# A change to a kernel

A Trainium2 kernel in Tile. Each change is traced through the code before it is run; then its result is given, and at the end why.

## The inputs

From the reference program:

~~~python
D_MODEL = 1024
BATCH = 1
SEQ = 1024
DEPTH = 1
N_HEADS_A = 4
HEAD_QK = 64
HEAD_V = 2 * HEAD_QK
ATTN_WIDTH = N_HEADS_A * HEAD_V
Q_BLOCK = 128
CONV_WIDTH = 512
CONV_KERNEL = 31
Q_COLS = N_HEADS_A * 2 * HEAD_QK
K_COLS = N_HEADS_A * 2 * HEAD_QK
V_COLS = ATTN_WIDTH
GLU_COLS = 2 * CONV_WIDTH
GATE_COLS = 2 * D_MODEL
IN_COLS = Q_COLS + K_COLS + V_COLS + GLU_COLS + GATE_COLS
D_FF = ((8 * D_MODEL + 3 * 256 - 1) // (3 * 256)) * 256
N_BUCKETS = 32
MAX_EXACT = 16
MAX_DISTANCE = 128
EPS = 1e-6
NEG_INF = -1e30
kernel_name = 'hybrid_diffattn_conformer_adaln_block'
_first_inputs = setup_inputs
_narrow_inputs = setup_inputs
~~~

The reference program's inputs, by name, type and shape:

~~~text
x: float32 [1, 1024, 1024]
c: float32 [1, 1024]
w_ada: float32 [1, 1024, 6144]
b_ada: float32 [1, 6144]
norm1_g: float32 [1, 1024]
norm2_g: float32 [1, 1024]
final_g: float32 [1024]
w_in: float32 [1, 1024, 4608]
lambda_q1: float32 [1, 64]
lambda_k1: float32 [1, 64]
lambda_q2: float32 [1, 64]
lambda_k2: float32 [1, 64]
rel_bias: float32 [32, 4]
attn_sub_g: float32 [1, 128]
w_o_attn: float32 [1, 512, 1024]
conv_w: float32 [1, 31, 512]
conv_b: float32 [1, 512]
conv_ln_g: float32 [1, 512]
conv_ln_b: float32 [1, 512]
w_o_conv: float32 [1, 512, 1024]
b_o_conv: float32 [1, 1024]
w_out: float32 [1, 1024, 1024]
w_ffn_in: float32 [1, 1024, 5632]
w_ffn_out: float32 [1, 2816, 1024]
~~~

## The kernel

This version passes the check below.

~~~python
import math
from contextlib import ExitStack
import concourse.bass as bass
import concourse.tile as tile
from concourse import mybir
from concourse.masks import make_identity
from concourse._compat import with_exitstack
F32 = mybir.dt.float32
F32R = mybir.dt.float32r
AF = mybir.ActivationFunctionType
ALU = mybir.AluOpType
AX = mybir.AxisListType
P = 128
S = 1024
D = 1024
KD = D // P
H = 4
DQ = 64
CONV = 31
NCV = 4
DFF = 2816
NFF = DFF // P
EPS = 1e-6
LAM_INIT = 0.8 - 0.6 * math.exp(0.0)
N_BUCKETS = 32
HB = 512
NSLOT = 32
NXS = 8
E2A = 500
NAD = 5
NCA = 1
AO = 1
CN = 7
AP = 7000
AW = 0
AA = 2
AG = 1
CVB = 512
A_MAX = 2.0 ** 64 * (1.0 - 2.0 ** -24)
SQ_MAX = 2.0 ** 118 * (1.0 - 2.0 ** -20)
O_BADA = 0
O_N1G = 48
O_N2G = 56
O_FG = 64
O_CB = 72
O_LNG = 76
O_LNB = 80
O_BOC = 84
O_SUBG = 92
O_CW = 93
N_VEC = O_CW + NCV * CONV
@with_exitstack
def tile_hybrid_block(ctx: ExitStack, tc: tile.TileContext, xT, vecs, cvec, lamv, relb, bsel, bmask, jrev,
                      w_ada, w_v, w_in, w_oa, w_oc, w_out, w_fi, w_fo, outT):
    nc = tc.nc
    V, A, T, G = nc.vector, nc.scalar, nc.tensor, nc.gpsimd
    const = ctx.enter_context(tc.tile_pool(name="const", bufs=1))
    wp = ctx.enter_context(tc.tile_pool(name="wp", bufs=2))
    tp = ctx.enter_context(tc.tile_pool(name="tp", bufs=4))
    sp = ctx.enter_context(tc.tile_pool(name="sp", bufs=NSLOT))
    dp = ctx.enter_context(tc.tile_pool(name="dp", bufs=1, space=bass.MemoryType.DRAM))
    def slot(name, dt=F32):
        return sp.tile([P, S], dt, tag="s4", name=name)
    def t2(name, dt=F32):
        return tp.tile([P, HB], dt, tag="t2", name=name)
    def table(name, after):
        with tc.issue_after(after.ins):
            return A.preload_act_table_set(name)
    def ln_exp_table(after):
        return table("natural_log_exp_and_others", after)
    def hf_sl(hf):
        return slice(hf * HB, (hf + 1) * HB)
    def split_hi(dst, src, scale=1.0):
        return A.activation(dst, src, AF.Copy, scale=scale)
    def split(hi, lo, src):
        split_hi(hi, src)
        V.tensor_tensor(out=lo, in0=src, in1=hi.bitcast(F32), op=ALU.subtract)
    def load_w(src, n, name):
        raw = wp.tile([P, D], F32, tag="wraw", name=f"wr_{name}")
        hi = wp.tile([P, D], F32R, tag="whi", name=f"wh_{name}")
        lo = wp.tile([P, D], F32R, tag="wlo", name=f"wl_{name}")
        nc.sync.dma_start(raw[:, :n], src)
        split(hi[:, :n], lo[:, :n], raw[:, :n])
        return hi, lo
    def mm3(out, sh, sl, mh, ml, start, stop):
        T.matmul(out, sh, mh, start=start, stop=False)
        T.matmul(out, sh, ml, start=False, stop=False)
        T.matmul(out, sl, mh, start=False, stop=stop)
    def gemm_half(ps, w, acts, hf):
        n = len(acts)
        for k, (ah, al) in enumerate(acts):
            ks = slice(k * P, (k + 1) * P)
            mm3(ps, w[0][:, ks], w[1][:, ks], ah[:, hf_sl(hf)], al[:, hf_sl(hf)], k == 0, k == n - 1)
    def sum_squares(st, m, src, n=KD):
        sq = t2("sq")
        last = A.activation(sq, src, AF.Square)
        if m == 0:
            sum_squares.acc = sq
        elif m < n - 1:
            V.tensor_tensor(out=sum_squares.acc, in0=sum_squares.acc, in1=sq, op=ALU.add)
        if m >= n - 2:
            T.matmul(st, ones, sq if m == n - 1 else sum_squares.acc, start=(m == n - 2), stop=(m == n - 1))
        return last
    def rstd_from(pss, scale, after=None):
        if after is not None:
            table("natural_log", after)
        rs = []
        for ps in pss:
            r = t2("rstd")
            rs.append(r)
            lns = A.activation(r, ps, AF.Ln, bias=eps, scale=scale)
        with tc.issue_after(lns.ins):
            for r in rs:
                A.activation(r, r, AF.Exp, scale=-0.5)
        return rs
    def col(g, k):
        return cols[:, g * KD + k:g * KD + k + 1]
    def ada_sum(g, k, ch):
        i = g * KD + k
        part = tp.tile([P, 1], F32, tag="part", name="part", bufs=4)
        for j, (acc, init) in enumerate(((col(g, k), bada[:, i:i + 1]), (part, 0.0))):
            js = hf_sl(j)
            V.tensor_tensor_reduce(out=ch[:, js], in0=ch[:, js], in1=crow[:, js], scale=1.0, scalar=init,
                                   op0=ALU.mult, op1=ALU.add, accum_out=acc)
        if g in (1, 4):
            og = (O_N1G if g == 1 else O_N2G) + k
            V.scalar_tensor_tensor(out=col(g, k), in0=col(g, k), scalar=part, in1=vec[:, og:og + 1], op0=ALU.add,
                                   op1=ALU.mult)
        else:
            V.tensor_tensor(out=col(g, k), in0=col(g, k), in1=part, op=ALU.add)
    ada_todo = [(g, k) for g in (2, 4, 3, 5) for k in range(KD)]
    def ada_step(pool, bufs):
        if ada_todo:
            g, k = ada_todo.pop(0)
            prio = tc.cur_priority
            tc.cur_priority = prio + AP
            ch = pool.tile([P, D], F32, tag="ada1", name="ada1", bufs=bufs)
            nc.sync.dma_start(ch, w_ada[g, k])
            ada_sum(g, k, ch)
            tc.cur_priority = prio
    def conv_fill(p):
        prio = tc.cur_priority
        tc.cur_priority = prio + 6000
        cv.append(slot(f"cv{p}"))
        cw = O_CW + p * CONV
        for a in range(0, S, CVB):
            out = cv[p]
            V.tensor_scalar(out=out[:, a:a + CVB], in0=u[p][:, a:a + CVB], scalar1=vec[:, cw + CONV - 1:cw + CONV],
                            scalar2=vec[:, O_CB + p:O_CB + p + 1], op0=ALU.mult, op1=ALU.add)
            for s in range(1, CONV):
                lo = max(a, s)
                V.scalar_tensor_tensor(out=out[:, lo:a + CVB], in0=u[p][:, lo - s:a + CVB - s],
                                       scalar=vec[:, cw + CONV - 1 - s:cw + CONV - s], in1=out[:, lo:a + CVB],
                                       op0=ALU.mult, op1=ALU.add)
        tc.cur_priority = prio
    vec = const.tile([P, N_VEC], F32, name="vec")
    nc.sync.dma_start(vec, vecs)
    ident = const.tile([P, P], F32, name="ident")
    ones = const.tile([P, P], F32, name="ones")
    G.memset(ones, 1.0)
    make_identity(nc, ident)
    eps = const.tile([P, 1], F32, name="eps")
    G.memset(eps, EPS)
    eps64 = const.tile([P, 1], F32, name="eps64")
    G.memset(eps64, EPS * 2.0 ** -64)
    heps = const.tile([P, 1], F32, name="heps")
    G.memset(heps, EPS * 2.0 ** -3)
    crow = const.tile([P, D], F32, name="crow")
    nc.sync.dma_start(crow, cvec.partition_broadcast(P))
    silu_c = A.activation(crow, crow, AF.Silu)
    ln_exp_table(silu_c)
    bada = const.tile([P, 6 * KD], F32, name="bada")
    V.tensor_copy(bada, vec[:, O_BADA:O_BADA + 6 * KD])
    for g in (1, 4):
        V.tensor_scalar(out=bada[:, g * KD:(g + 1) * KD], in0=bada[:, g * KD:(g + 1) * KD], scalar1=1.0, scalar2=None,
                        op0=ALU.add)
    cols = const.tile([P, 6 * KD], F32, name="cols")
    hhi = [slot(f"hhi{k}", F32R) for k in range(KD)]
    hlo = [slot(f"hlo{k}", F32R) for k in range(KD)]
    hacts = list(zip(hhi, hlo))
    vf = []
    aT = []
    u = []
    cv = []
    with tc.tile_pool(name="psS", bufs=2, space=bass.MemoryType.PSUM) as psS, \
            tc.tile_pool(name="psG", bufs=2, space=bass.MemoryType.PSUM) as psG, \
            tc.tile_pool(name="psT", bufs=2, space=bass.MemoryType.PSUM) as psT:
        def bankT(name):
            return psT.tile([P, HB], F32, tag="T", name=name)
        def bankG(name):
            return psG.tile([P, HB], F32, tag="G", name=name)
        def rms_stat(get):
            ps = bankT("stat")
            for k in range(KD):
                sq = t2("sq")
                A.activation(sq, get(k), AF.Square)
                T.matmul(ps, ones, sq, start=(k == 0), stop=(k == KD - 1))
            return rstd_from([ps], 1.0 / D)[0]
        def make_h(k, hf, xf, rstd, eng):
            hs = hf_sl(hf)
            eng.tensor_tensor(out=xf, in0=xf, in1=rstd, op=ALU.mult)
            A.activation(xf, xf, AF.Identity, bias=col(0, k), scale=col(1, k))
            split(hhi[k][:, hs], hlo[k][:, hs], xf)
        def qk_tiles(h):
            return ([slot(f"qp{h}{j}", F32R) for j in range(2)], [slot(f"kd{h}{j}", F32R) for j in range(2)],
                    slot(f"kl{h}", F32R))
        def rows(j):
            return slice(j * DQ, (j + 1) * DQ)
        def evac_q(ps, qk, hf):
            hs = hf_sl(hf)
            for j in range(2):
                q = qk[0][j]
                split_hi(q[rows(j), hs], ps[rows(j)], -0.125)
                V.scalar_tensor_tensor(out=q[rows(1 - j), hs], in0=ps[rows(j)], scalar=-0.125,
                                       in1=q.bitcast(F32)[rows(j), hs], op0=ALU.mult, op1=ALU.subtract)
        def evac_k(ps, qk, hf):
            hs = hf_sl(hf)
            for j in range(2):
                kd = qk[1][j]
                split_hi(kd[rows(j), hs], ps[rows(j)])
                split_hi(kd[rows(1 - j), hs], ps[rows(j)])
                V.tensor_tensor(out=qk[2][rows(j), hs], in0=ps[rows(j)], in1=kd.bitcast(F32)[rows(j), hs],
                                op=ALU.subtract)
        def evac_v(ps, t):
            for h in range(H):
                split_hi(vf[h][:, t * P:(t + 1) * P], ps[:, h * P:(h + 1) * P])
        with tc.tile_pool(name="st", bufs=2) as st:
            def xtile(k, hf):
                t = st.tile([P, HB], F32, tag="xs", name=f"xs{k}", bufs=8)
                nc.sync.dma_start(t, xT[k][:, hf_sl(hf)])
                return t
            def ada_load():
                k = len(adas)
                adas.append([])
                for g in range(2):
                    ch = st.tile([P, D], F32, tag="ada", name="adac", bufs=NAD)
                    nc.sync.dma_start(ch, w_ada[g, k])
                    adas[k].append(ch)
            def wv_load():
                k = len(wvh)
                wl = slot(f"wvl{k}", F32R)
                wh = slot(f"wvh{k}", F32R)
                wr = wp.tile([P, D], F32, tag="wraw", name="wvr")
                nc.sync.dma_start(wr.rearrange("p (a n) -> p a n", a=2), w_v[k:k + 2].rearrange("a p n -> p a n"))
                split(wh, wl, wr)
                wvh.extend([wh[:, 0:HB], wh[:, HB:S]])
                wvl.extend([wl[:, 0:HB], wl[:, HB:S]])
            warm = bankT("warm")
            for _ in range(20):
                T.matmul(warm[:, 0:P], ones, ones, start=True, stop=True)
            adas, wvh, wvl = [], [], []
            ada_load()
            xs = [xtile(k, 0) for k in range(KD)]
            wv_load()
            ada_load()
            ada_load()
            qk = qk_tiles(0)
            rstd0 = rms_stat(lambda k: xs[k])
            xs1 = []
            wqk = []
            for k in range(KD):
                for g in range(2):
                    ada_sum(g, k, adas[k][g])
                make_h(k, 0, xs[k], rstd0, G)
                if k == 0:
                    vps = [psS.tile([P, S], F32, tag="S", name="vacc") for _ in range(2)]
                    wqk = [load_w(w_in[j * H], D, f"qk0{j}") for j in range(2)]
                    gps = [bankG("g0q"), bankG("g0k")]
                ks = slice(k * P, (k + 1) * P)
                for t in range(4):
                    tcs = slice(t * P, (t + 1) * P)
                    mm3(vps[t // 2][:, hf_sl(t % 2)], hhi[k][:, tcs], hlo[k][:, tcs], wvh[k], wvl[k],
                        k == 0, k == KD - 1)
                for j, w in enumerate(wqk):
                    mm3(gps[j], w[0][:, ks], w[1][:, ks], hhi[k][:, 0:HB], hlo[k][:, 0:HB], k == 0, k == KD - 1)
                if k % 2 == 1 and k < KD - 1:
                    wv_load()
                if k + 3 < KD:
                    ada_load()
                xs1.append(xtile(k, 1))
            vf.extend(slot(f"vf{h}") for h in range(H))
            rstd1 = rms_stat(lambda k: xs1[k])
            for t in range(4):
                evac_v(vps[t // 2][:, hf_sl(t % 2)], t)
            evac_q(gps[0], qk, 0)
            evac_k(gps[1], qk, 0)
            for k in range(KD):
                make_h(k, 1, xs1[k], rstd1, V)
            gps = [bankG("g1q"), bankG("g1k")]
            vps = [psS.tile([P, S], F32, tag="S", name="vacc") for _ in range(2)]
            for k in range(KD):
                ks = slice(k * P, (k + 1) * P)
                for j, w in enumerate(wqk):
                    mm3(gps[j], w[0][:, ks], w[1][:, ks], hhi[k][:, HB:S], hlo[k][:, HB:S], k == 0, k == KD - 1)
                for t in range(4, 8):
                    tcs = slice(t * P, (t + 1) * P)
                    mm3(vps[t // 2 - 2][:, hf_sl(t % 2)], hhi[k][:, tcs], hlo[k][:, tcs], wvh[k], wvl[k],
                        k == 0, k == KD - 1)
            evac_q(gps[0], qk, 1)
            evac_k(gps[1], qk, 1)
            for t in range(4, 8):
                evac_v(vps[t // 2 - 2][:, hf_sl(t % 2)], t)
        ax = ctx.enter_context(ExitStack())
        wt = ax.enter_context(tc.tile_pool(name="wt", bufs=8))
        Bw = wt.tile([P, H, 2 * P], F32, name="Bw", tag="Bw", bufs=1)
        nlam = const.tile([P, 1], F32, name="nlam")
        g08 = const.tile([P, 1], F32, name="g08")
        lt = t2("lt")[:, 0:4 * DQ].rearrange("p (a n) -> p a n", a=4)
        nc.sync.dma_start(lt, lamv.partition_broadcast(P))
        le = tp.tile([P, 2], F32, tag="le", name="le", bufs=1)
        for j in range(2):
            V.tensor_tensor(out=lt[:, 2 * j, :], in0=lt[:, 2 * j, :], in1=lt[:, 2 * j + 1, :], op=ALU.mult)
            V.tensor_reduce(out=le[:, j:j + 1], in_=lt[:, 2 * j, :], axis=AX.X, op=ALU.add)
        A.activation(le, le, AF.Exp)
        V.tensor_tensor(out=nlam, in0=le[:, 0:1], in1=le[:, 1:2], op=ALU.subtract)
        V.tensor_scalar(out=nlam, in0=nlam, scalar1=LAM_INIT, scalar2=-1.0, op0=ALU.add, op1=ALU.mult)
        V.tensor_scalar(out=g08, in0=vec[:, O_SUBG:O_SUBG + 1], scalar1=(1.0 - LAM_INIT) * 2.0 ** -32, scalar2=None,
                        op0=ALU.mult)
        rb = tp.tile([N_BUCKETS, H], F32, tag="rb", name="rb", bufs=1)
        nc.sync.dma_start(rb, relb)
        bs = t2("bs")
        nc.sync.dma_start(bs[:N_BUCKETS, 0:384], bsel)
        bm = t2("bm")
        nc.sync.dma_start(bm[:H, 0:384], bmask)
        bps = bankT("bps")
        T.matmul(bps[:H, 0:384], rb, bs[:N_BUCKETS, 0:384], start=True, stop=True)
        V.tensor_tensor(out=bm[:H, 0:384], in0=bps[:H, 0:384], in1=bm[:H, 0:384], op=ALU.add)
        brow = dp.tile([H, 384], F32, name="brow")
        nc.sync.dma_start(brow, bm[:H, 0:384])
        jr = t2("jr")
        nc.sync.dma_start(jr[:, 0:P], jrev)
        for hp in range(0, H, 2):
            hk = t2("hk")
            for j in range(2):
                r0 = brow[hp + j:hp + j + 1, 0:256]
                nc.sync.dma_start(hk[:, j * 2 * P:(j + 1) * 2 * P],
                                  bass.AP(tensor=r0.tensor, offset=r0.offset, ap=[[1, P], [1, 2 * P]]))
            hps = bankT("hps")
            T.matmul(hps, jr[:, 0:P], hk, start=True, stop=True)
            V.tensor_copy(Bw[:, hp:hp + 2, :].rearrange("p a n -> p (a n)"), hps)
        def gemm_qk(h):
            qk = qk_tiles(h)
            for j, ev in ((1, evac_k), (0, evac_q)):
                w = load_w(w_in[j * H + h], D, f"qk{h}{j}")
                for hf in range(2):
                    ps = bankG("gqk")
                    gemm_half(ps, w, hacts, hf)
                    ev(ps, qk, hf)
            return qk
        def softmax_block(h, i, qk):
            n = (i + 1) * P
            qs = slice(i * P, (i + 1) * P)
            mn = tp.tile([P, 4], F32, tag="mn", name="mn", bufs=4)
            ls = tp.tile([P, 2], F32, tag="ls", name="ls", bufs=4)
            w0 = max(0, i - 1) * P
            bw = Bw[:, h, :] if i >= 1 else Bw[:, h, P:2 * P]
            def scores(j, ps):
                q, kd, kl = qk[0][j], qk[1][j], qk[2]
                for c0 in range(0, n, HB):
                    cs = slice(c0, min(n, c0 + HB))
                    T.matmul(ps[:, cs], q[:, qs], kd[:, cs], start=True, stop=False)
                    T.matmul(ps[:, cs], q[rows(j), qs], kl[rows(j), cs], start=False, stop=True)
            def softmax(j, ps, e):
                init = mn[:, 2 + j:3 + j] if i >= 2 else 3.0e38
                V.tensor_tensor_reduce(out=ps[:, w0:n], in0=ps[:, w0:n], in1=bw, scale=1.0, scalar=init,
                                       op0=ALU.add, op1=ALU.min, accum_out=mn[:, j:j + 1])
                return A.activation(e[:, :n], ps[:, :n], AF.Exp, bias=mn[:, j:j + 1], scale=-1.0,
                                    accum_out=ls[:, j:j + 1])
            if n <= HB:
                pt = psS.tile([P, S], F32, tag="S", name="sc")
                et = wt.tile([P, S], F32, tag="e", name="e", bufs=4)
                pss = [pt[:, hf_sl(j)] for j in range(2)]
                es = [et[:, hf_sl(j)] for j in range(2)]
                for j in range(2):
                    scores(j, pss[j])
                if i >= 2:
                    V.tensor_reduce(out=mn[:, 2:4], in_=pt.rearrange("p (j n) -> p j n", j=2)[:, :, 0:w0], axis=AX.X,
                                    op=ALU.min)
                for j in range(2):
                    last = softmax(j, pss[j], es[j])
            else:
                es = []
                for j in range(2):
                    ps = psS.tile([P, S], F32, tag="S", name="sc")
                    scores(j, ps)
                    V.tensor_reduce(out=mn[:, 2 + j:3 + j], in_=ps[:, 0:w0], axis=AX.X, op=ALU.min)
                    e = wt.tile([P, S], F32, tag="e", name="e", bufs=4)
                    last = softmax(j, ps, e)
                    es.append(e)
            V.reciprocal(ls, ls)
            if n >= E2A:
                V.tensor_tensor(out=ls[:, 1:2], in0=ls[:, 1:2], in1=nlam, op=ALU.mult)
                last = A.activation(es[1][:, :n], es[1][:, :n], AF.Copy, scale=ls[:, 1:2])
            else:
                V.tensor_scalar(out=es[1][:, :n], in0=es[1][:, :n], scalar1=ls[:, 1:2], scalar2=nlam, op0=ALU.mult,
                                op1=ALU.mult)
            V.scalar_tensor_tensor(out=es[0][:, :n], in0=es[0][:, :n], scalar=ls[:, 0:1], in1=es[1][:, :n],
                                   op0=ALU.mult, op1=ALU.add)
            return es[0], last
        def av_pair(h, jp, ws, vh, vl):
            tiles = []
            for t in range(jp + 1):
                last = t == jp
                wps = bankT("wps")
                for kb in (2 * t, 2 * t + 1):
                    for qi in range(2):
                        if kb > 2 * jp + qi:
                            continue
                        c0 = (kb - 2 * t) * 2 * P + qi * P
                        if last and kb == 2 * jp + 1:
                            c0 = 2 * P
                        T.transpose(wps[:, c0:c0 + P], ws[qi][:, kb * P:(kb + 1) * P], ident)
                n = 3 * P if last else 4 * P
                th = wt.tile([P, HB], F32R, tag="wt", name="wth")
                tl = wt.tile([P, HB], F32R, tag="wt", name="wtl")
                split(th[:, :n], tl[:, :n], wps[:, :n])
                tiles.append((th, tl))
            av = bankT("av")
            nkb = 2 * jp + 2
            for kb in range(nkb):
                th, tl = tiles[kb // 2]
                ks = slice(kb * P, (kb + 1) * P)
                if kb == nkb - 1:
                    o, cs = av[:, P:2 * P], slice(2 * P, 3 * P)
                else:
                    o, cs = av[:, 0:2 * P], slice((kb % 2) * 2 * P, (kb % 2) * 2 * P + 2 * P)
                mm3(o, vh[:, ks], vl[:, ks], th[:, cs], tl[:, cs], kb == 0, kb == nkb - 1)
            V.tensor_scalar(out=aT[h][:, jp * 2 * P:(jp + 1) * 2 * P], in0=av[:, 0:2 * P], scalar1=A_MAX, scalar2=-A_MAX,
                            op0=ALU.min, op1=ALU.max)
        def a_norm(h, hf):
            hs = hf_sl(hf)
            af = aT[h][:, hs]
            sq = t2("asq")
            A.activation(sq, af, AF.Square, scale=2.0 ** -5)
            ps = bankT("astat")
            T.matmul(ps, ones, sq, start=True, stop=True)
            sc = 2.0 ** (10 - 7 - 64)
            r = t2("arstd")
            A.activation(r, ps, AF.Ln, bias=eps64, scale=sc)
            A.activation(r, r, AF.Exp, scale=-0.5)
            last = A.activation(sq, r, AF.Square)
            V.scalar_tensor_tensor(out=sq, in0=ps, scalar=heps, in1=sq, op0=ALU.add, op1=ALU.mult)
            A.activation(sq, sq, AF.Copy, bias=1.5, scale=-0.5 * sc)
            V.tensor_tensor(out=r, in0=r, in1=sq, op=ALU.mult)
            V.scalar_tensor_tensor(out=r, in0=ps, scalar=SQ_MAX, in1=r, op0=ALU.is_lt, op1=ALU.mult)
            V.scalar_tensor_tensor(out=af, in0=af, scalar=g08, in1=r, op0=ALU.mult, op1=ALU.mult)
            return last
        def glu(p):
            ut = slot(f"u{p}")
            gt = slot(f"gt{p}")
            u.append(ut)
            for i, t in ((0, ut), (1, gt)):
                w = load_w(w_in[2 * H + NCV * i + p], D, f"gl{p}{i}")
                for hf in range(2):
                    ps = bankG("gl")
                    gemm_half(ps, w, hacts, hf)
                    A.activation(t[:, hf_sl(hf)], ps, AF.Copy)
            return gt
        for h in range(H):
            aT.append(slot(f"a{h}"))
            vh = slot(f"vh{h}", F32R)
            vl = slot(f"vl{h}", F32R)
            split(vh, vl, vf[h])
            for jp in range(3, -1, -1):
                ws = [softmax_block(h, 2 * jp + qi, qk) for qi in range(2)]
                av_pair(h, jp, [w for w, _ in ws], vh, vl)
                if AA >= 4 or AA > jp:
                    ada_step(wt, 1)
                if jp == 2:
                    a_norm(h, 1)
                elif jp == 0:
                    last = a_norm(h, 0)
            gt = glu(h)
            with tc.issue_after(last.ins):
                sig = A.activation(gt, gt, AF.Sigmoid)
            if h < H - 1:
                ln_exp_table(sig)
            V.tensor_tensor(out=u[h], in0=u[h], in1=gt, op=ALU.mult)
            if h < NCA:
                conv_fill(h)
            if h < H - 1:
                qk = gemm_qk(h + 1)
        ax.close()
    with tc.tile_pool(name="ps2", bufs=6, space=bass.MemoryType.PSUM) as ps2, \
            tc.tile_pool(name="ps3", bufs=2, space=bass.MemoryType.PSUM) as ps3, \
            tc.tile_pool(name="sx", bufs=NXS) as sx:
        def xslot(name, dt=F32):
            return sx.tile([P, S], dt, tag="x4", name=name)
        def bank(name):
            return ps2.tile([P, HB], F32, tag="B", name=name)
        def bank3(name):
            return ps3.tile([P, HB], F32, tag="C", name=name)
        aacts = []
        for h in range(H):
            th = slot(f"ah{h}", F32R)
            tl = slot(f"al{h}", F32R)
            split(th, tl, aT[h])
            aacts.append((th, tl))
        for p in range(NCA, NCV):
            conv_fill(p)
        cacts = []
        def conv_norm():
            mus = []
            for hf in range(2):
                hs = hf_sl(hf)
                ps = bank3("mu")
                for p in range(NCV):
                    T.matmul(ps, ones, cv[p][:, hs], start=(p == 0), stop=(p == NCV - 1))
                mu = t2("mu")
                A.activation(mu, ps, AF.Copy, scale=1.0 / (NCV * P))
                mus.append(mu)
            pvs = []
            for hf in range(2):
                hs = hf_sl(hf)
                pv = bank3("var")
                for p in range(NCV):
                    cf = cv[p][:, hs]
                    V.tensor_tensor(out=cf, in0=cf, in1=mus[hf], op=ALU.subtract)
                    sq = t2("csq")
                    last = A.activation(sq, cf, AF.Square)
                    T.matmul(pv, ones, sq, start=(p == 0), stop=(p == NCV - 1))
                pvs.append(pv)
            rs = rstd_from(pvs, 1.0 / (NCV * P), last)
            for p in range(NCV):
                ch, cl = slot(f"cvh{p}", F32R), slot(f"cvl{p}", F32R)
                cacts.append((ch, cl))
                for hf in range(2):
                    cf = cv[p][:, hf_sl(hf)]
                    V.tensor_tensor(out=cf, in0=cf, in1=rs[hf], op=ALU.mult)
                A.activation(cv[p], cv[p], AF.Silu, bias=vec[:, O_LNB + p:O_LNB + p + 1],
                             scale=vec[:, O_LNG + p:O_LNG + p + 1])
                split(ch, cl, cv[p])
        GA = 2 * H + 2 * NCV
        y = []
        for m in range(KD):
            yf = xslot(f"y{m}")
            y.append(yf)
            wg = load_w(w_in[GA + m], D, f"ga{m}")
            for hf in range(2):
                ps = bank("ga")
                gemm_half(ps, wg, hacts, hf)
                A.activation(yf[:, hf_sl(hf)], ps, AF.Sigmoid)
            wo = load_w(w_oa[m], HB, f"oa{m}")
            for hf in range(2):
                ps = bank("oa")
                gemm_half(ps, wo, aacts, hf)
                V.tensor_tensor(out=yf[:, hf_sl(hf)], in0=ps, in1=yf[:, hf_sl(hf)], op=ALU.mult)
        sgcs = []
        for m in range(KD):
            if m == CN:
                conv_norm()
            wg = load_w(w_in[GA + KD + m], D, f"gc{m}")
            sg = slot(f"sgc{m}")
            sgcs.append(sg)
            for hf in range(2):
                ps = bank("gc")
                gemm_half(ps, wg, hacts, hf)
                A.activation(sg[:, hf_sl(hf)], ps, AF.Sigmoid)
                if AG:
                    ada_step(sx, 2)
        if CN == KD:
            conv_norm()
        yacts = []
        for m in range(KD):
            wo = load_w(w_oc[m], HB, f"oc{m}")
            yh = slot(f"yh{m}", F32R)
            yl = slot(f"yl{m}", F32R)
            yacts.append((yh, yl))
            if AO:
                ada_step(sx, 2)
            for hf in range(2):
                hs = hf_sl(hf)
                sg = sgcs[m][:, hs]
                ps = bank("oc")
                gemm_half(ps, wo, cacts, hf)
                V.scalar_tensor_tensor(out=sg, in0=ps, scalar=vec[:, O_BOC + m:O_BOC + m + 1],
                                       in1=sg, op0=ALU.add, op1=ALU.mult)
                V.tensor_tensor(out=sg, in0=y[m][:, hs], in1=sg, op=ALU.add)
                split(yh[:, hs], yl[:, hs], sg)
        x1 = [slot(f"x1_{m}") for m in range(KD)]
        h2hi = [slot(f"h2h{m}", F32R) for m in range(KD)]
        h2lo = [slot(f"h2l{m}", F32R) for m in range(KD)]
        for hf in range(2):
            hs = hf_sl(hf)
            st = bank3("st2")
            for m in range(KD):
                nc.sync.dma_start(x1[m][:, hs], xT[m][:, hs])
                w = load_w(w_out[m], D, f"wo{hf}{m}")
                if AW:
                    ada_step(sx, 2)
                ps = bank("wo")
                gemm_half(ps, w, yacts, hf)
                V.scalar_tensor_tensor(out=x1[m][:, hs], in0=ps, scalar=col(2, m), in1=x1[m][:, hs],
                                       op0=ALU.mult, op1=ALU.add)
                last = sum_squares(st, m, x1[m][:, hs])
            r = rstd_from([st], 1.0 / D, last)[0]
            for m in range(KD):
                lf = t2("h2f")
                V.tensor_tensor(out=lf, in0=x1[m][:, hs], in1=r, op=ALU.mult)
                A.activation(lf, lf, AF.Identity, bias=col(3, m), scale=col(4, m))
                split(h2hi[m][:, hs], h2lo[m][:, hs], lf)
        h2acts = [(h2hi[m], h2lo[m]) for m in range(KD)]
        GS = 4
        groups = [list(range(a, min(a + GS, NFF))) for a in range(0, NFF, GS)]
        for gi, grp in enumerate(groups):
            g_acts = []
            for f in grp:
                wg = load_w(w_fi[f], D, f"fg{f}")
                wu = load_w(w_fi[NFF + f], D, f"fu{f}")
                gh = slot(f"gh{f}", F32R)
                gl = slot(f"gl{f}", F32R)
                for hf in range(2):
                    hs = hf_sl(hf)
                    ada_step(sx, 2)
                    pg = bank("fg")
                    gemm_half(pg, wg, h2acts, hf)
                    sg = t2("fsg")
                    A.activation(sg, pg, AF.Silu)
                    pu = bank("fu")
                    gemm_half(pu, wu, h2acts, hf)
                    lf = t2("gf")
                    V.tensor_tensor(out=lf, in0=pu, in1=sg, op=ALU.mult)
                    split(gh[:, hs], gl[:, hs], lf)
                g_acts.append((gh, gl))
            n = len(grp)
            last = gi == len(groups) - 1
            if not last:
                for m in range(KD):
                    w = load_w(w_fo[m][:, grp[0] * P:(grp[0] + n) * P], n * P, f"fo{gi}{m}")
                    for hf in range(2):
                        hs = hf_sl(hf)
                        ps = bank("fo")
                        gemm_half(ps, w, g_acts, hf)
                        V.scalar_tensor_tensor(out=x1[m][:, hs], in0=ps, scalar=col(5, m), in1=x1[m][:, hs],
                                               op0=ALU.mult, op1=ALU.add)
            else:
                wl = []
                for q in range(0, KD, S // (n * P)):
                    nm = S // (n * P)
                    lo = slot("fol", F32R)
                    hi = slot("foh", F32R)
                    raw = wp.tile([P, D], F32, tag="wraw", name="for")
                    nc.sync.dma_start(raw.rearrange("p (m c) -> p m c", m=nm),
                                      w_fo[q:q + nm, :, grp[0] * P:(grp[0] + n) * P].rearrange("m p c -> p m c"))
                    split(hi, lo, raw)
                    for i in range(nm):
                        wl.append((hi[:, i * n * P:(i + 1) * n * P], lo[:, i * n * P:(i + 1) * n * P]))
                for hf in range(2):
                    hs = hf_sl(hf)
                    stf = bank3("stf")
                    for m in range(KD):
                        ps = bank("fo")
                        gemm_half(ps, wl[m], g_acts, hf)
                        V.scalar_tensor_tensor(out=x1[m][:, hs], in0=ps, scalar=col(5, m), in1=x1[m][:, hs],
                                               op0=ALU.mult, op1=ALU.add)
                        last_sq = sum_squares(stf, m, x1[m][:, hs])
                    r = rstd_from([stf], 1.0 / D, last_sq)[0]
                    for m in range(KD):
                        V.scalar_tensor_tensor(out=x1[m][:, hs], in0=x1[m][:, hs], scalar=vec[:, O_FG + m:O_FG + m + 1],
                                               in1=r, op0=ALU.mult, op1=ALU.mult)
                        nc.sync.dma_start(outT[m][:, hs], x1[m][:, hs])
def _bias_consts():
    import numpy as np
    j = np.arange(384)
    dist = 255 - j
    n = np.maximum(dist, 0)
    large = 16 + (np.log(np.maximum(n, 1).astype(np.float32) / np.float32(16))
                  / np.float32(math.log(128 / 16)) * np.float32(16)).astype(np.int32)
    bucket = np.where(n < 16, n, np.minimum(large, N_BUCKETS - 1))
    sel = np.zeros((N_BUCKETS, 384), np.float32)
    for i in range(384):
        if dist[i] >= 0:
            sel[bucket[i], i] -= 1.0
            sel[N_BUCKETS - 1, i] += 1.0
    mask = np.where(dist < 0, np.float32(1e30), np.float32(0.0)).astype(np.float32)
    return sel, np.ascontiguousarray(np.broadcast_to(mask, (H, 384)))
def kernel(x, c, w_ada, b_ada, norm1_g, norm2_g, final_g, w_in, lambda_q1, lambda_k1, lambda_q2, lambda_k2,
           rel_bias, attn_sub_g, w_o_attn, conv_w, conv_b, conv_ln_g, conv_ln_b, w_o_conv, b_o_conv,
           w_out, w_ffn_in, w_ffn_out):
    import numpy as np
    import concourse.bacc as bacc
    from concourse.bass_utils import run_bass_kernel_spmd
    def slabs(w):
        k, n = w.shape
        return np.ascontiguousarray(np.transpose(w.reshape(k // P, P, n // P, P), (2, 1, 0, 3))).reshape(n // P, P, k)
    def vcol(v):
        return np.transpose(np.reshape(v, (-1, P)))
    asn = np.asarray
    x, c, w_ada, w_in = asn(x), asn(c), asn(w_ada), asn(w_in)
    xT = np.ascontiguousarray(np.transpose(x[0])).reshape(KD, P, S)
    cw = np.transpose(asn(conv_w)[0].reshape(CONV, NCV, P), (2, 1, 0)).reshape(P, NCV * CONV)
    vecs = np.ascontiguousarray(np.concatenate(
        [vcol(asn(b_ada)[0]), vcol(asn(norm1_g)[0]), vcol(asn(norm2_g)[0]), vcol(asn(final_g)), vcol(asn(conv_b)[0]),
         vcol(asn(conv_ln_g)[0]), vcol(asn(conv_ln_b)[0]), vcol(asn(b_o_conv)[0]), vcol(asn(attn_sub_g)[0]),
         cw], axis=1))
    lamv = np.ascontiguousarray(np.concatenate(
        [asn(lambda_q1)[0], asn(lambda_k1)[0], asn(lambda_q2)[0], asn(lambda_k2)[0]])).reshape(4, DQ)
    sel, mask = _bias_consts()
    wada = np.ascontiguousarray(np.transpose(w_ada[0])).reshape(6, KD, P, D)
    wv = np.ascontiguousarray(w_in[0][:, 1024:1536]).reshape(KD, P, HB)
    wi = slabs(np.concatenate([w_in[0][:, :1024], w_in[0][:, 1536:]], axis=1))
    named = [
        ("xT", xT), ("vecs", vecs), ("cvec", np.ascontiguousarray(c[0])), ("lamv", lamv), ("relb", np.ascontiguousarray(asn(rel_bias))),
        ("bsel", sel), ("bmask", mask), ("jrev", np.ascontiguousarray(np.eye(P, dtype=np.float32)[::-1])), ("w_ada", wada), ("w_v", wv), ("w_in", wi),
        ("w_oa", slabs(asn(w_o_attn)[0])), ("w_oc", slabs(asn(w_o_conv)[0])), ("w_out", slabs(asn(w_out)[0])),
        ("w_fi", slabs(asn(w_ffn_in)[0])), ("w_fo", slabs(asn(w_ffn_out)[0])),
    ]
    nc = bacc.Bacc("TRN2", target_bir_lowering=False, num_devices=1)
    arrays, args = {}, []
    for n, a in named:
        arrays[f"in_{n}"] = a
        args.append(nc.dram_tensor(f"in_{n}", a.shape, mybir.dt.from_np(a.dtype), kind="ExternalInput").ap())
    out = nc.dram_tensor("out_0_dram", (KD, P, S), F32, kind="ExternalOutput").ap()
    with tile.TileContext(nc) as tc:
        tile_hybrid_block(tc, *args, out)
    print("SCHED", tc.stats.sim_time_ns)
    r = run_bass_kernel_spmd(nc, [arrays], core_ids=[0])
    oT = r.results[0]["out_0_dram"]
    return np.ascontiguousarray(np.transpose(oT.reshape(D, S))).reshape(1, S, D)
~~~

## The check

Each version is built for the chip and then run in the instruction-level simulator with its race detector on. The run must end, and the outputs must be finite and agree with the reference within bounds. A version can fail by a data race, a semaphore race, a deadlock, NaN or inf, wrong values, a read of memory that it has not written, or a refusal by the build. The simulator fills memory that was never written with NaN and refuses most reads of bytes that still belong to an earlier tile. Tile gives a tile its slot at its first write; tiles of one tag take their slots in the order in which the code first writes them, while other ready work may be reordered; a deadlock over slots is found when the kernel is built.

## Change 1, to the kernel above

~~~diff
--- before.py
+++ after.py
@@ -29,13 +29,14 @@
 E2A = 500
 NAD = 5
 NCA = 1
+CVB = 512
+AA = 0
+AP = 7000
+AP2 = 0
 AO = 1
+AO2 = 2
+AW = 2
 CN = 7
-AP = 7000
-AW = 0
-AA = 2
-AG = 1
-CVB = 512
 A_MAX = 2.0 ** 64 * (1.0 - 2.0 ** -24)
 SQ_MAX = 2.0 ** 118 * (1.0 - 2.0 ** -20)
 O_BADA = 0
@@ -129,11 +130,11 @@
         else:
             V.tensor_tensor(out=col(g, k), in0=col(g, k), in1=part, op=ALU.add)
     ada_todo = [(g, k) for g in (2, 4, 3, 5) for k in range(KD)]
-    def ada_step(pool, bufs):
+    def ada_step(pool, bufs, low):
         if ada_todo:
             g, k = ada_todo.pop(0)
             prio = tc.cur_priority
-            tc.cur_priority = prio + AP
+            tc.cur_priority = prio + low
             ch = pool.tile([P, D], F32, tag="ada1", name="ada1", bufs=bufs)
             nc.sync.dma_start(ch, w_ada[g, k])
             ada_sum(g, k, ch)
@@ -464,8 +465,8 @@
             for jp in range(3, -1, -1):
                 ws = [softmax_block(h, 2 * jp + qi, qk) for qi in range(2)]
                 av_pair(h, jp, [w for w, _ in ws], vh, vl)
-                if AA >= 4 or AA > jp:
-                    ada_step(wt, 1)
+                if AA > jp:
+                    ada_step(wt, 1, AP)
                 if jp == 2:
                     a_norm(h, 1)
                 elif jp == 0:
@@ -556,18 +557,18 @@
                 ps = bank("gc")
                 gemm_half(ps, wg, hacts, hf)
                 A.activation(sg[:, hf_sl(hf)], ps, AF.Sigmoid)
-                if AG:
-                    ada_step(sx, 2)
         if CN == KD:
             conv_norm()
+        for _ in range(AO2):
+            ada_step(sx, 2, AP2)
         yacts = []
         for m in range(KD):
             wo = load_w(w_oc[m], HB, f"oc{m}")
             yh = slot(f"yh{m}", F32R)
             yl = slot(f"yl{m}", F32R)
             yacts.append((yh, yl))
-            if AO:
-                ada_step(sx, 2)
+            for _ in range(AO):
+                ada_step(sx, 2, AP2)
             for hf in range(2):
                 hs = hf_sl(hf)
                 sg = sgcs[m][:, hs]
@@ -586,8 +587,8 @@
             for m in range(KD):
                 nc.sync.dma_start(x1[m][:, hs], xT[m][:, hs])
                 w = load_w(w_out[m], D, f"wo{hf}{m}")
-                if AW:
-                    ada_step(sx, 2)
+                for _ in range(AW):
+                    ada_step(sx, 2, AP2)
                 ps = bank("wo")
                 gemm_half(ps, w, yacts, hf)
                 V.scalar_tensor_tensor(out=x1[m][:, hs], in0=ps, scalar=col(2, m), in1=x1[m][:, hs],
@@ -611,7 +612,7 @@
                 gl = slot(f"gl{f}", F32R)
                 for hf in range(2):
                     hs = hf_sl(hf)
-                    ada_step(sx, 2)
+                    ada_step(sx, 2, AP2)
                     pg = bank("fg")
                     gemm_half(pg, wg, h2acts, hf)
                     sg = t2("fsg")
~~~

### Trace

1. Hunks in order.
 - Constants: `CVB` stays 512, `AP` stays 7000, `AO` stays 1, `CN` stays 7. `AA` goes 2→0, `AW` 0→2, `AG` is deleted, `AP2 = 0` and `AO2 = 2` are new.
 - `ada_step` gains `low`, added to `tc.cur_priority`. Touches tag `ada1`, tag `part`, tile `cols`.
 - Attention call: condition `AA > jp`, pool `wt`, one buffer.
 - Gate-c loop: the `if AG` call is removed. `for _ in range(AO2)` is added before `yacts`.
 - `w_oc` loop: `range(AO)` steps per m.
 - `w_out` loop: `range(AW)` steps per (hf, m).
 - FFN call: passes `AP2`.

2. Names. Does any use of `AG` or a two-argument call survive? `if AG:` sat only in the gate-c loop and is gone. The calls are `ada_step(wt, 1, AP)`, three `ada_step(sx, 2, AP2)` before the FFN, and one in the FFN. Every call has three arguments. `col` and `conv_fill` use none of the changed constants. No name error.

3. The work list. `ada_todo = [(g, k) for g in (2, 4, 3, 5) for k in range(KD)]` has 32 items: 0–7 are g=2, 8–15 g=4, 16–23 g=3, 24–31 g=5. `cols` is never memset; each column is written first by `ada_sum` through `accum_out=acc`. A column read before its step in code order would be a read of unwritten memory, because Tile derives dependencies only from earlier traced accesses. The count must therefore be redone.

4. Steps before `w_out`. Attention: jp runs 3, 2, 1, 0 and `0 > jp` is never true, so 0 steps (formerly jp 1 and 0, times 4 heads, 8 steps). Gate-c: 0 (formerly 16). `AO2`: 2 steps, items 0 and 1. `w_oc`, m=0: item 2; m=3: item 5; m=7: item 9. Total 10, so all of g=2 plus (4,0) and (4,1) is traced. Groups 0 and 1 are still written in the `st` phase by `ada_sum(g, k, adas[k][g])`.

5. Reads of `col(2, m)`. At hf=0, m=0 the code first runs two steps (items 10, 11), then `V.scalar_tensor_tensor(... scalar=col(2, m) ...)`. Item 0 was traced in step 4, and so was item 7 for m=7. Closed by `for _ in range(AO): ada_step(sx, 2, AP2)` running eight times after the two from `AO2`.

6. Reads of `col(3, m)` and `col(4, m)`. They come in the hf=0 body after the m loop: `A.activation(lf, lf, AF.Identity, bias=col(3, m), scale=col(4, m))`. The m loop adds 2 × 8 = 16 steps: m=0 takes items 10, 11; m=3 takes 16, 17; m=6 takes 22, 23; m=7 takes 24, 25. Total 26. The last one needed is item 23, (3,7). Margin is two items, and the reads follow the whole loop rather than m=7 alone. Closed.

7. Reads of `col(5, m)`. hf=1: m=0 takes items 26, 27; m=2 takes 30, 31; from m=3 on `if ada_todo` is false. The list is empty before the FFN, and the first `col(5, m)` read is in group 0's `w_fo` loop. The FFN calls do nothing. Closed.

8. Slots. Can the denser steps cycle on `ada1`, with two buffers? Each tile is first written by `nc.sync.dma_start(ch, w_ada[g, k])` and last accessed by the two `tensor_tensor_reduce` calls. Those need `crow`, `bada`, `part` and `cols`, none of which waits for a later `ada1` tile. The third tile waits only for the first tile's reduces. `part`, four buffers, is read by the following sum and released. No instruction of a step takes an `s4`, `t2`, `wraw` or `x4` slot, so the sequence of first writes in those tags is the same as before. No cycle found.

9. Priority. With `low` 0, `tc.cur_priority = prio + low` leaves the step at its place in the code and the restore returns to `prio`. Can that reorder an access to a column? Priority selects among ready work only; the write of `col(2,m)` and its read overlap, so they carry a RAW edge. In `ada_sum`, the read-modify-write of `col(g, k)` with `part` is likewise tracked. The Trainium skill says a same-engine read-after-write on VectorE needs a semaphore, as a [P,1] scalar is otherwise read stale ("VectorE: DVE Perf Modes"). Here Tile generates the waits for those edges, and nothing is in a critical section. Closed.

10. Table loads and `issue_after`. The added steps hold only sync DMA and VectorE instructions. `rstd_from` attaches its edges to ScalarE instructions, and `last = sum_squares(...)` is not reassigned by a step. No activation moves between table sets.

11. Space. `wt` loses its `ada1` tag: Bw 4 KiB + `wt` 8×2 KiB + `e` 4×4 KiB = 36 KiB, formerly 40. `sx` is still 8×4 + 2×4 = 40 KiB, with const, `wp`, `tp`, `sp` unchanged. The largest concurrent total does not rise. The `sx` area overlays the closed `wt` area and may reach 4 KiB not used before; the DMA fills all 1024 columns of `ada1` before a reduce reads them, so no unwritten byte is read.

12. Operands and values. `ch` is [128, 1024] from `w_ada[g, k]`, [128, 1024]. The arithmetic of `ada_sum` and the one visit to each (g, k) are unchanged, so every column gets the same value as before. DMA rows are 4 KiB runs, one per partition, far below the 65,535 descriptors per engine that the Trainium skill gives for SP ("DMA: Bandwidth & Descriptors"). PSUM banks are not touched.

13. Weighing. The riskiest new access is the hf=0 read of `col(3, 7)`: it needs 24 steps in code order and has 2 + 8 + 16 = 26, closed by `for _ in range(AW)` with `AW = 2`. `col(2, 0..7)` is covered with 10 against 8. Slots, space and ordering show no fault. The forecast is that the version passes.

Verdict before the run: it passes the check (chance of passing: 95 in 100).

### Result

The version passed the check.

## Why change 1 passed

A near version read memory that it had not written, or went out of bounds:

~~~text
RuntimeError: Attempt to read data for sbuf tensor cols_92 (id: 14) accessed memory that's uninitialized
~~~

From that version to this one:

~~~diff
--- before.py
+++ after.py
@@ -36,5 +36,5 @@
 AO = 1
 AO2 = 2
-AW = 1
+AW = 2
 CN = 7
 A_MAX = 2.0 ** 64 * (1.0 - 2.0 ** -24)
~~~

The rule comes from the code and the message: each column of `cols` has one writer, `ada_sum`, and a read placed before it in code order finds unwritten bytes. `cols` is never memset.

The tightest place is the hf=0 tail of the `w_out` phase, `bias=col(3, m), scale=col(4, m)`. `ada_todo` runs g=2, 4, 3, 5 with eight columns each, so these reads need the first 24 steps. Attention now gives none and the gate-c loop none. `AO2` gives 2, the `w_oc` loop 8, and the hf=0 `w_out` loop 2 × 8 = 16 through `for _ in range(AW)`. That makes 26, two to spare. The first two hf=1 trips add 4 steps and bring the count to 30, and the third empties the list at 32, before any `col(5, m)` read.

The near version differs only in `AW = 1`. Its count is 2 + 8 + 8 = 18, so g=4 is complete but g=3 has only k=0 and k=1. By that count `col(3, 2)` is the first column read unwritten. The message names `cols_92` but no column, so that column is likely rather than shown. `col(2, m)` is safe in both versions, since 10 steps precede the loop.

The trace in hindsight. The forecast was right. Step 6 decided it: 10 steps before the `w_out` loop plus 16 inside hf=0 make 26 against the 24 needed, and the near version's 18 falls short at the same reads. The pass settles the doubt of step 8 about a slot cycle on `ada1`, since a deadlock over slots is found when the kernel is built, and, for the simulator, that of step 11 about unwritten bytes in the `sx` area. The semaphore waits of step 9 gave no race in the simulator; a chip was not run. No step rested on left-out lines.

To carry over. When a change moves or re-counts calls that pop a work list filling columns of one tile, count the pops in code order before the first read of each group, including reads placed between two passes of the same loop.
